# A change to a kernel

A Trainium2 kernel in raw Bass. Each change is traced through the code before it is run; then its result is given, and at the end why.

## The inputs

From the reference program:

~~~python
D_MODEL = 1024
BATCH = 1
SEQ = 512
DEPTH = 1
HEAD_DIM = 64
A_HEADS = 8
A_KV = 2
A_GROUP = A_HEADS // A_KV
A_WINDOW = 128
B_HEADS = 8
B_KV = 2
B_GROUP = B_HEADS // B_KV
CMP_LEN = 32
CMP_STRIDE = 16
CMP_HIDDEN = 256
SLC_LEN = 64
SLC_TOPK = 16
B_WINDOW = 512
Q_BLOCK = 128
REL_BUCKETS = 32
REL_MAX_EXACT = 16
REL_MAX_DIST = 128
PEER_HEADS = 8
PEER_KEYS = 128
PEER_EXPERTS = PEER_KEYS * PEER_KEYS
PEER_QDIM = 256
PEER_HALF = PEER_QDIM // 2
PEER_TOPK = 16
PEER_CHUNK = 128
PLE_DIM = 256
EPS = 1e-6
A_QW = A_HEADS * HEAD_DIM
A_KVW = A_KV * HEAD_DIM
B_QW = B_HEADS * HEAD_DIM
B_KVW = B_KV * HEAD_DIM
IN_SPLIT_SIZES = (A_QW, A_KVW, A_KVW, B_QW, B_KVW, B_KVW, B_KVW, B_KVW, B_KVW, B_KVW, 3 * B_HEADS, 2 * D_MODEL)
IN_COLS = sum(IN_SPLIT_SIZES)
kernel_name = "hybrid_swa_nsa_peer_block"
_drawn_inputs = setup_inputs
def setup_inputs(seed: int = 0) -> dict:
    key = jax.random.key(seed)
    ks = jax.random.split(key, 32)
    f32 = jnp.float32
    def nrm(k, shape, scale):
        return jax.random.normal(k, shape, f32) * scale
    L, D = DEPTH, D_MODEL
    return {
        'x': nrm(ks[0], (BATCH, SEQ, D), 1.0),
        'p': nrm(ks[1], (DEPTH, BATCH, SEQ, PLE_DIM), 1.0),
        'g_mix': 1.0 + nrm(ks[2], (L, D), 0.05),
        'w_in': nrm(ks[3], (L, D, IN_COLS), D ** -0.5),
        'a_sink': nrm(ks[4], (L, A_KV, A_GROUP), 0.5),
        'rel_bias': nrm(ks[5], (REL_BUCKETS, A_HEADS + B_HEADS), 0.5),
        'cmp_pos': nrm(ks[6], (L, CMP_LEN, HEAD_DIM), 0.1),
        'cmp_k_w1': nrm(ks[7], (L, CMP_LEN * HEAD_DIM, CMP_HIDDEN), (CMP_LEN * HEAD_DIM) ** -0.5),
        'cmp_k_w2': nrm(ks[8], (L, CMP_HIDDEN, HEAD_DIM), CMP_HIDDEN ** -0.5),
        'cmp_v_w1': nrm(ks[9], (L, CMP_LEN * HEAD_DIM, CMP_HIDDEN), (CMP_LEN * HEAD_DIM) ** -0.5),
        'cmp_v_w2': nrm(ks[10], (L, CMP_HIDDEN, HEAD_DIM), CMP_HIDDEN ** -0.5),
        'w_up_a': nrm(ks[11], (L, A_QW, D), A_QW ** -0.5),
        'w_up_b': nrm(ks[12], (L, B_QW, D), B_QW ** -0.5),
        'w_o': nrm(ks[13], (L, D, D), D ** -0.5),
        'g_ffn': 1.0 + nrm(ks[14], (L, D), 0.05),
        'peer_wq': nrm(ks[15], (L, D, PEER_HEADS * PEER_QDIM), D ** -0.5),
        'peer_k1': nrm(ks[16], (L, PEER_KEYS, PEER_HALF), PEER_HALF ** -0.5),
        'peer_k2': nrm(ks[17], (L, PEER_KEYS, PEER_HALF), PEER_HALF ** -0.5),
        'peer_u': nrm(ks[18], (L, PEER_EXPERTS, D), D ** -0.5),
        'peer_v': nrm(ks[19], (L, PEER_EXPERTS, D), 0.5),
        'g_ple': 1.0 + nrm(ks[20], (L, D), 0.05),
        'w_ple_gate': nrm(ks[21], (L, D, D), D ** -0.5),
        'w_ple': nrm(ks[22], (L, PLE_DIM, D), PLE_DIM ** -0.5),
        'g_final': 1.0 + nrm(ks[23], (D,), 0.05),
    }
def setup_inputs(seed=0):
    import zlib
    import numpy as np
    out = dict(_drawn_inputs(seed))
    spreads = {}
    factors = {'a_sink': 6.374, 'g_ple': 6.548}
    for name, (base, spread) in spreads.items():
        noise = np.random.default_rng([zlib.crc32(name.encode()), seed]).standard_normal(out[name].shape)
        drawn = base * np.exp(spread * noise) if base else spread * noise
        out[name] = __import__('jax').numpy.asarray(drawn.astype(out[name].dtype))
    for name, factor in factors.items():
        out[name] = (out[name] * factor).astype(out[name].dtype)
    return out
~~~

## The kernel

This version passes the check below. Parts that the changes do not touch are left out, as marked.

~~~python
import math
from contextlib import ExitStack
import numpy as np
import concourse.bass as bass
from concourse import mybir
D = 1024
S = 512
P = 128
TILES = S // P
KC = D // P
HALF = 512
DH = 64
HEADS = 8
# ... lines 14 to 17 left out
NCMP = S // CMP_STRIDE - CMP_LEN // CMP_STRIDE + 1
LPAIR = CMP_LEN // 2
PK = 128
PH = 8
TK = 16
# ... lines 23 to 27 left out
RUNS = [(0, 1, 16), (1, 1, 8), (2, 1, 5), (3, 1, 4), (4, 1, 3), (5, 3, 2), (8, 8, 1)]
NCAND = sum(na * nb for _, na, nb in RUNS)
LOW_RUNS = [(0, 1, 0, 8), (1, 1, 0, 4), (2, 2, 0, 2), (4, 4, 0, 1)]
HIGH_RUNS = [(0, 1, 8, 16), (1, 1, 4, 8), (2, 1, 2, 5), (3, 1, 2, 4), (4, 1, 1, 3), (5, 3, 1, 2), (8, 8, 0, 1)]
NLOW = sum(na * (b1 - b0) for _, na, b0, b1 in LOW_RUNS)
ROW_LEN = [nb for _, na, nb in RUNS for _ in range(na)]
ROW_START = [sum(ROW_LEN[:r]) for r in range(TK)]
PICK_ORDER = [h * TK + k for h0, h1, k0 in ((0, 4, 0), (4, 8, 0), (0, 8, 8)) for h in range(h0, h1)
              for k in range(k0, k0 + 8)]
# ... lines 37 to 47 left out
B_WQ1 = B_WO1 + KC
NBLK = B_WQ1 + 2 * PH
NPACK = B_UP1 + 2 * PH
RING = 5
SLOTS = 8
NG = 2
DT = (TILES - NG) * P
CHUNKS = PK
SRING = 4
WGRP = 4
WG = DT // WGRP
FIRST_MIX = 62
TURN_AT = 59
# ... lines 61 to 66 stand in the diff
    width = S + P
    out = np.zeros((BUCKETS + 1, width), np.float32)
    for y in range(width):
        dist = y - (P - 1)
        if dist < 0:
            out[BUCKETS, y] = 1.0
            continue
        b = dist
        if dist >= MAX_EXACT:
            b = MAX_EXACT + int(math.log(dist / MAX_EXACT) / math.log(MAX_DIST / MAX_EXACT) * (BUCKETS - MAX_EXACT))
            b = min(b, BUCKETS - 1)
        out[b, y] = 1.0
    return out
def build(nc, a, out):
    f32, i32, u32 = mybir.dt.float32, mybir.dt.int32, mybir.dt.uint32
    ALU, ACT, AX = mybir.AluOpType, mybir.ActivationFunctionType, mybir.AxisListType
    V, T, A, G = nc.vector, nc.tensor, nc.scalar, nc.gpsimd
    ctx = ExitStack()
    with ctx:
        def sb(name, shape, dt=f32):
            return ctx.enter_context(nc.sbuf_tensor(name, shape, dt))
        def sem(name):
            return ctx.enter_context(nc.semaphore(name))
# ... lines 90 to 97 left out
        eidx = sb("eidx", [P, NG * COLS], i32)
        gate = sb("gate", [P, NG * COLS])
        stat = sb("stat", [P, 64])
        dots = sb("dots", [P, NG, COLS])
        wts = sb("wts", [P, NG, COLS])
        relb = sb("relb", [BUCKETS + 1, 2 * HEADS])
        epsc = sb("epsc", [P, 1])
        candno = sb("candno", [P, NCAND])
        late_gelu = sb("late_gelu", [P, LATE, DT])
        ARENA = 50176
        ar = sb("arena", [P, ARENA])
        def place(start, shape, dt=None):
            n = int(np.prod(shape))
            assert start + n <= ARENA, (start, shape)
# ... lines 112 to 114 left out
            if len(shape) == 2:
                v = v.rearrange("p (a b) -> p a b", a=shape[0])
            if len(shape) == 3:
                v = v.rearrange("p (a b c) -> p a b c", a=shape[0], b=shape[1])
# ... lines 119 to 128 left out
        slots = [place(SL + i * D, [D])[0] for i in range(SLOTS - 2)] + [xs[:, t, :] for t in range(NG, TILES)]
        assert SL + (SLOTS - 2) * D <= XS
        mix_rows = sum(STEP_ROWS[s % len(STEP_ROWS)] for s in range(WG + 1))
        early_sums = EARLY_DOTS + mix_rows - NG * COLS
        low_slots = NG * COLS + -(-early_sums // SLOTS) * SLOTS
        vslots = slots[:SLOTS - 2] + [place(H2 + i * D, [D])[0] for i in range(2)]
        def row_slot(n):
            return (slots if n < low_slots else vslots)[n % SLOTS]
# ... lines 137 to 162 left out
        s12_0, _ = place(2048, [2 * PH, PK])
        s12_1, _ = place(4096, [2 * PH, PK])
# ... lines 165 to 170 left out
        for t in range(2, TILES):
            v, ra = place(ra, [2 * PH, PK])
            s12.append(v)
        assert ra == 64 * DT + KC * S
        hn = [None] * TILES
        for t in (2, 3, 0):
            hn[t], ra = place(ra, [D])
        scr = hn[0]
        vals, idxu = [None] * 2, [None] * 2
        for par in range(2):
            vals[par], ra = place(ra, [2 * PH, TK])
            idxu[par], ra = place(ra, [2 * PH, TK], u32)
        idxf, ra = place(ra, [2 * PH, TK])
        cand, ra = place(ra, [PH, NCAND])
        crest, ra = place(ra, [PH, NCAND])
        cidx, ra = place(ra, [PH, NCAND])
        assert ra <= 112 * DT
        hn[1], _ = place(120 * DT, [D])
# ... lines 189 to 192 left out
        posf, ra = place(ra, [PH, TK])
        esel, ra = place(ra, [PH, TK])
# ... lines 195 to 204 left out
        assert ha == XS + NG * D
# ... lines 206 to 216 left out
        psum = ctx.enter_context(nc.psum_tensor("psum", [P, 8, HALF], f32))
        ps = [psum[:, i, :] for i in range(8)]
        dot_rows = [psum[:, 2 * t:2 * t + 2, :].rearrange("p a b -> p (a b)") for t in range(NG)]
# ... lines 220 to 227 left out
        rdram = nc.dram_tensor("bias_rows", (2 * HEADS, S + P), f32, kind="Internal").ap()
# ... lines 229 to 237 left out
        rows_normed = sem("rows_normed")
        rows_turned = sem("rows_turned")
# ... lines 240 to 262 left out
        probs_turned = sem("probs_turned")
        turned_out_act = sem("turned_out_act")
        turned_out_dve = sem("turned_out_dve")
        values_added = sem("values_added")
        heads_out = sem("heads_out")
        gate_made = sem("gate_made")
        gate_out = sem("gate_out")
        gate_sig = sem("gate_sig")
        up_made = sem("up_made")
        merged = sem("merged")
        wo_ready = sem("wo_ready")
        wo_added = sem("wo_added")
        query_ready = sem("query_ready")
# ... lines 276 to 281 stand in the diff
        row_gathered = [sem(f"row_gathered{b}") for b in range(SLOTS)]
        row_used = sem("row_used")
        rows_stashed = sem("rows_stashed")
        rows_back = sem("rows_back")
        stream_loaded = [sem(f"stream_loaded{i}") for i in range(SRING)]
        split_ready = sem("split_ready")
        dense_gates_ready = sem("dense_gates_ready")
        picks_turned = sem("picks_turned")
        picks_out = sem("picks_out")
        dense_scores = sem("dense_scores")
        dense_gelu = sem("dense_gelu")
        hot1_ready = sem("hot1_ready")
        hot2_apart = sem("hot2_apart")
# ... lines 295 to 303 left out
        dot_rows_ready = sem("dot_rows_ready")
# ... lines 305 to 326 left out
        for n_, rh_, br_ in BATCH:
            PAIRS.append(PAIRS[-1] + len(key_tiles(n_, br_)))
# ... lines 329 to 348 left out
            if b < B_WO1:
                return query_ready, (b - B_WQ0) // 2 + 1
            if b < B_WQ1:
                return (wo_block_used, KC + b - B_WO1) if b < B_WQ1 - 1 else (wo_ready, 8)
            return query_ready, PH + (b - B_WQ1) // 2 + 1
        def packed(b):
            if b < B_UP1:
                return b
            if b < B_WQ0:
                return B_UP0 + b - B_UP1
            if b < B_WO1:
                return B_UP1 + b - B_WQ0
            if b < B_WQ1:
# ... lines 362 to 367 stand in the diff
        FIRST_TAIL = 80
        ORDER = (0, 2, 3, 1)
        TURN_BANK = (2, 6, 2, 6)
        EMBED = (0, 4, 0, 4)
        block = ctx.enter_context(nc.Block())
        @block.sync
        def _(sp):
            for t in range(TILES):
                sp.dma_start(xs[:, t, :], a["x"][t * P:(t + 1) * P, :]).then_inc(x_loaded[t], 16)
            sp.dma_start(small[:, :], a["small"]).then_inc(consts_loaded, 16)
            sp.dma_start(relb[0:BUCKETS, :], a["rel_bias"]).then_inc(rel_loaded, 16)
            sp.dma_start(hot[:, :], a["hot"]).then_inc(rel_loaded, 16)
            for b in range(NBLK):
# ... lines 381 to 383 left out
                if b == RING - 1:
# ... lines 385 to 387 left out
                    for h in range(2 * HEADS):
                        w = 2 * P if h < HEADS else S
                        dst = biasA[:, h, :] if h < HEADS else biasB[:, h - HEADS, :]
                        src = bass.AP(tensor=rdram.tensor, offset=h * (S + P), ap=[[1, P], [1, w]])
                        sp.dma_start(dst, src).then_inc(bias_tiles_loaded, 16)
# ... lines 393 to 399 left out
            for i in range(2 * CHUNKS):
# ... lines 401 to 404 left out
                src = a["ut"][i, :, :] if i < CHUNKS else a["vd"][i - CHUNKS, :, :]
                sp.dma_start(stream[:, i % SRING, :], src).then_inc(stream_loaded[i % SRING], 16)
                if i == CHUNKS + SRING - 1:
                    sp.wait_ge(mix_made, WG)
                    for t in range(NG):
                        sp.dma_start(xs[:, t, :], xdram[t, :, :]).then_inc(rows_back, 16)
                if i == CHUNKS + FIRST_TAIL:
                    sp.wait_ge(row_used, low_slots)
                    for t in range(NG, TILES):
                        sp.dma_start(xs[:, t, :], xdram[t, :, :]).then_inc(rows_back, 16)
                piece, off = divmod(i - CHUNKS - TAIL_W, 4)
                if off == 0 and 0 <= piece < KC:
                    sp.wait_ge(values_made, 4 * piece + 4)
                    sp.dma_start(wpg[:, piece, :], a["w_pg"][:, piece, :]).then_inc(consts_loaded, 16)
                if off == 0 and KC <= piece < KC + 2:
# ... lines 420 to 432 left out
        def _(pool):
            G.memset(epsc[:, :], EPS).then_inc(pool_consts_set, 1)
            G.iota(iota[:, :], pattern=[[1, P]], base=0, channel_multiplier=0,
                   allow_small_or_imprecise_dtypes=True).then_inc(pool_consts_set, 1)
            G.memset(ident[:, :], 0.0).then_inc(pool_consts_set, 1)
            G.memset(cmask, 0.0).then_inc(pool_consts_set, 1)
            pool.wait_ge(pool_consts_set, 4)
            G.affine_select(out=ident[:, :], in_=ident[:, :], compare_op=ALU.not_equal, fill=1.0, base=0,
                            pattern=[[-1, P]], channel_multiplier=1).then_inc(pool_consts_set, 1)
            G.affine_select(out=cmask, in_=cmask, compare_op=ALU.is_ge, fill=NEG, base=-(CMP_LEN - 1),
                            pattern=[[P, TILES], [-CMP_STRIDE, NCMP]], channel_multiplier=1).then_inc(pool_consts_set, 1)
            for i, (n, rh, br) in enumerate(BATCH):
                w = NCMP if br == CMP else P * len(key_tiles(n, br))
                pool.wait_ge(scale_ready, i + 1)
                for r in range(REP):
                    last = G.tensor_scalar(sw[:, i % 3, r, 0:w], sw[:, i % 3, r, 0:w],
                                           scl[:, i, r:r + 1], None, ALU.mult)
                last.then_inc(probs_ready, 1)
            def gather(n):
                values, k = divmod(n, NG * COLS)
                col = k // COLS * COLS + PICK_ORDER[k % COLS]
                if n == 0:
                    pool.wait_ge(merged, 2 * KC)
                    pool.wait_ge(experts_known, 1)
                if n == 4 * 8:
                    pool.wait_ge(experts_known, 3)
                if n == COLS:
                    pool.wait_ge(experts_known, 4)
                if n == SLOTS - 2:
                    pool.wait_ge(rows_stashed, 16 * TILES)
                    pool.wait_ge(rows_normed, 2 * TILES)
                if n >= SLOTS:
                    pool.wait_ge(row_used, n - SLOTS + 1)
                if low_slots <= n < low_slots + SLOTS and n % SLOTS >= SLOTS - 2:
                    pool.wait_ge(dense_scores, CHUNKS)
# ... lines 468 to 475 stand in the diff
            def after(ins):
                nac[0] += 1
                ins.then_inc(act_step, 1)
                act.wait_ge(act_step, nac[0])
            act.wait_ge(pool_consts_set, 1)
            def norm_rows(t, col, sq):
                after(A.activation(sq[t], xs[:, t, :], ACT.Square, accum_out=stat[:, col + t:col + t + 1]))
            def first_root(t):
                A.activation(stat[:, 4 + t:5 + t], stat[:, t:t + 1], ACT.Sqrt, scale=1.0 / D,
                             bias=epsc[:, :]).then_inc(rms_ready, 1)
            A.activation(stat[:, 63:64], epsc[:, :], ACT.Sqrt)
            for t in (0, 2):
# ... lines 488 to 496 left out
            for k in range(KC):
                act.wait_ge(rows_turned, k + 1)
                A.activation(hT[:, k, :], ps[k][:, :], ACT.Copy, scale=gmix[:, k:k + 1]).then_inc(hT_ready, 1)
            for j in range(11):
                act.wait_ge(proj_ready, j + 1)
                q = j < 4 or 5 <= j < 9
                A.activation(qk[:, j, :], ps[j % 8], ACT.Copy, scale=SCALE if q else 1.0).then_inc(proj_out, 1)
            for t in range(TILES):
                act.wait_ge(proj_ready, ZT + t + 1)
                A.activation(vn[:, t, :], ps[(ZT + t) % 8][:, 0:NAT_COLS], ACT.Copy).then_inc(proj_out, 1)
            act.wait_ge(proj_out, 11 + TILES)
            for t in range(TILES):
                last = A.activation(gsig[:, t, :], vn[:, t, 384:408], ACT.Sigmoid)
            last.then_inc(proj_out, 1)
            for kv in range(2):
                act.wait_ge(cmp_hidden_ready, kv + 1)
                for hb in range(2):
                    last = A.activation(gT[:, kv, hb, :], hidden(kv, hb), ACT.Gelu_apprx_tanh)
                last.then_inc(cmp_gelu_ready, 1)
            def pt_evac(i):
                n, rh, br = BATCH[i]
                rowsn = NCMP if br == CMP else P
                for q in range(PAIRS[i], PAIRS[i + 1]):
                    if q % 2 == 0:
# ... lines 521 to 523 left out
                        A.activation(pts[0:rowsn, q % 4, :], ps[5 + q % 2][0:rowsn, :], ACT.Copy).then_inc(turned_out_act, 1)
            for i in range(len(BATCH) + 2):
                if i >= 2:
                    pt_evac(i - 2)
                if i < len(BATCH):
# ... lines 529 to 531 left out
                    if br == SWA:
                        A.activation(esk[:, i, :], esk[:, i, :], ACT.Exp)
                    for r in range(REP):
                        last = A.activation(sw[:, i % 3, r, 0:w], sw[:, i % 3, r, 0:w], ACT.Exp,
                                            bias=nm[:, i, r:r + 1], accum_out=den[:, i, r:r + 1])
                    last.then_inc(exp_ready, 1)
                    if i % 2:
                        m, j = divmod(i // 2, 2)
                        act.wait_ge(gate_made, i // 2 + 1)
                        A.activation(gz[:, :, m, j * HT:(j + 1) * HT], ps[4].rearrange("p (h n) -> p h n", h=2),
                                     ACT.Copy).then_inc(gate_out, 1)
            act.wait_ge(gate_out, 2 * KC)
            for h in range(2):
                for m in range(0, KC, 2):
                    A.activation(gz[:, h, m:m + 2, :], gz[:, h, m:m + 2, :], ACT.Sigmoid).then_inc(gate_sig, 1)
            def peer_norm(t0, t1):
                for t in range(t0, t1):
                    act.wait_ge(wo_added, 2 * t + 2)
                    norm_rows(t, 8, hn)
                    A.activation(stat[:, 12 + t:13 + t], stat[:, 8 + t:9 + t], ACT.Sqrt, scale=1.0 / D,
                                 bias=epsc[:, :]).then_inc(rms_ready, 1)
            def turned_evac(h2T, h):
                for b in range(4):
                    act.wait_ge(rows_turned, KC + 4 * h + b + 1)
                    A.activation(h2T[:, 2 * b:2 * b + 2, :], ps[4 * h + b].rearrange("p (a b) -> p a b", a=2),
                                 ACT.Copy).then_inc(hT_ready, 1)
            def query_evac(h, p):
                act.wait_ge(query_ready, PH * h + p + 1)
                A.activation(qT[:, 2 * p:2 * p + 2, :], ps[4 + p % 2].rearrange("p (a b) -> p a b", a=2),
                             ACT.Copy).then_inc(query_out, 1)
            def score_evac(h, p):
                act.wait_ge(keyscores_ready, PH * h + p + 1)
                for t in range(2):
                    A.activation(s12[2 * h + t][:, 2 * p:2 * p + 2, :],
                                 ps[6 + p % 2][:, t * 2 * PK:(t + 1) * 2 * PK].rearrange("p (a b) -> p a b", a=2),
                                 ACT.Copy).then_inc(keyscores_out, 1)
# ... lines 568 to 573 left out
            def gate_exp(t):
                act.wait_ge(gate_args_ready, t + 1)
                A.activation(gdif[:, t, :], gdif[:, t, :], ACT.Exp).then_inc(gate_exps_ready, 1)
            def tail_norm(o):
                t = ORDER[o]
                act.wait_ge(sum_out, o + 1)
                A.activation(tjunk, xs[:, t, :], ACT.Square, accum_out=stat[:, 16 + t:17 + t]).then_inc(tail_rms, 1)
                act.wait_ge(tail_rms, 2 * o + 1)
                A.activation(stat[:, 32 + t:33 + t], stat[:, 16 + t:17 + t], ACT.Sqrt, scale=1.0 / D, bias=epsc[:, :]).then_inc(tail_rms, 1)
            def tail_gate(o):
                t = ORDER[o]
                act.wait_ge(tail_rrms, o + 1)
                for c in range(2):
                    act.wait_ge(tail_gate_made, 2 * o + c + 1)
                    A.activation(tsig[:, o % 2, c * HALF:(c + 1) * HALF], ps[TURN_BANK[o] + c], ACT.Sigmoid,
                                 scale=stat[:, 36 + t:37 + t]).then_inc(tail_gate_ready, 1)
            def tail_last_norm(o):
                t = ORDER[o]
                act.wait_ge(tail_added, o + 1)
                A.activation(tjunk, xs[:, t, :], ACT.Square, accum_out=stat[:, 20 + t:21 + t]).then_inc(final_rms, 1)
                act.wait_ge(final_rms, 2 * o + 1)
                A.activation(stat[:, 40 + t:41 + t], stat[:, 20 + t:21 + t], ACT.Sqrt, scale=1.0 / D, bias=epsc[:, :]).then_inc(final_rms, 1)
            peer_norm(0, 2)
# ... lines 597 to 602 stand in the diff
            gate_exp(1)
            def gelu_dots(t):
                act.wait_ge(row_used, COLS * (t + 1))
                A.activation(dots[:, t, :], dots[:, t, :], ACT.Gelu_apprx_tanh).then_inc(gelu_ready, 1)
            def dense_activate(c):
                late = WGRP * groups_before(c)
                sc = chunk_scores(c)
                act.wait_ge(dense_scores, c + 1)
                if late:
                    if c - LATE > FIRST_MIX:
                        act.wait_ge(late_applied, c - LATE - FIRST_MIX)
                    last = A.activation(late_gelu[:, c % LATE, 0:late], sc[:, 0:late], ACT.Gelu_apprx_tanh)
                if late < DT:
                    last = A.activation(mixed[:, c, late:DT], sc[:, late:DT], ACT.Gelu_apprx_tanh)
                last.then_inc(dense_gelu, 1)
            def copy_mix(g):
                c0 = first_copied(g)
                act.wait_ge(mix_made, g + 1)
                A.activation(mixed[:, c0:CHUNKS, WGRP * g:WGRP * (g + 1)],
                             mix_bank(g).rearrange("p (j c) -> p c j", j=WGRP)[:, c0:CHUNKS, :],
                             ACT.Copy).then_inc(mix_copied, 1)
            def part_hots(g):
                if g >= 2:
                    act.wait_ge(mix_made, g - 1)
                for j in range(WGRP):
                    tok = WGRP * g + j
                    last = A.activation(hot2[:, g % 2, j, :], iota[:, :], ACT.Abs, scale=-1.0,
                                        bias=pickT[:, 1, tok:tok + 1])
                last.then_inc(hot2_apart, 1)
            def gate_hots(g):
                act.wait_ge(hot2_apart, g + 1)
                for j in range(WGRP):
                    tok = WGRP * g + j
                    last = A.activation(hot2[:, g % 2, j, :], hot2[:, g % 2, j, :], ACT.Relu,
                                        scale=pickT[:, 3, tok:tok + 1], bias=pickT[:, 2, tok:tok + 1])
                last.then_inc(hot2_gated, 1)
            for c in range(CHUNKS):
                if c == 8:
                    act.wait_ge(experts_known, 3)
                if c == TURN_AT:
                    act.wait_ge(picks_turned, 2)
                    A.activation(pickT[:, 0:2, :], ps[4].rearrange("p (a b) -> p a b", a=2), ACT.Copy).then_inc(picks_out, 1)
                    A.activation(pickT[:, 2, :], ps[5][:, 0:DT], ACT.Copy).then_inc(picks_out, 1)
                    A.activation(pickT[:, 3, :], ps[5][:, 0:DT], ACT.Copy, scale=-1.0).then_inc(picks_out, 1)
# ... lines 647 to 678 left out
        def _(dve):
            ndv = [0]
            def after(ins):
                ndv[0] += 1
                ins.then_inc(dve_step, 1)
                dve.wait_ge(dve_step, ndv[0])
            V.memset(relb[BUCKETS:BUCKETS + 1, :], NEG).then_inc(mask_row_set, 1)
            def first_square(t):
                dve.wait_ge(x_loaded[t], 16)
                V.tensor_tensor_reduce(out=early[:, t, :], in0=xs[:, t, :], in1=xs[:, t, :], scale=1.0, scalar=0.0,
                                       op0=ALU.mult, op1=ALU.add, accum_out=stat[:, t:t + 1]).then_inc(squares_ready, 1)
            def first_norm(t):
                dve.wait_ge(rms_ready, t + 1)
                after(V.reciprocal(stat[:, 24 + t:25 + t], stat[:, 4 + t:5 + t]))
                V.tensor_scalar(early[:, t, :], xs[:, t, :], stat[:, 24 + t:25 + t], None, ALU.mult).then_inc(rows_normed, 1)
# ... lines 694 to 700 left out
            after(V.tensor_copy(rbias[0:2 * HEADS, HALF:S + P], ps[7][0:2 * HEADS, 0:P]))
            V.memset(rbias[0:HEADS, 2 * P - 1:S + P], NEG).then_inc(bias_rows_out, 1)
            dve.wait_ge(pool_consts_set, 6)
            off = 0
            for a0, na, b0, b1 in LOW_RUNS + HIGH_RUNS:
                for x in range(na):
                    start = ROW_START[a0 + x]
                    V.tensor_copy(candno[:, off:off + b1 - b0], iota[:, start + b0:start + b1])
                    off += b1 - b0
            for kv in range(2):
                j = 11 + kv
                dve.wait_ge(proj_ready, j + 1)
                for g in range(GROUPS):
                    src = ps[j % 8][g * DH:(g + 1) * DH, :]
                    for par in range(2):
                        v = bass.AP(tensor=src.tensor, offset=src.offset + par,
                                    ap=[list(src.ap[0]), [2, LPAIR], [CMP_STRIDE, NCMP]])
                        pos = posT[g * DH:(g + 1) * DH, par:CMP_LEN:2].unsqueeze(2).broadcast_to([DH, LPAIR, NCMP])
                        V.tensor_tensor(cm[par * DH:(par + 1) * DH, kv, :, g * NCMP:(g + 1) * NCMP], v, pos,
                                        ALU.add).then_inc(windows_ready, 1)
# ... lines 721 to 730 left out
            def scores(i):
# ... lines 732 to 734 left out
                if br == CMP:
                    dve.wait_ge(scores_ready, 4 * i + 4)
                    src = psum[:, 0:2, 0:2 * NCMP].rearrange("p g (r c) -> p g r c", r=2)
                    mask = cmask[:, n, :].unsqueeze(1).unsqueeze(1).broadcast_to([P, 2, 2, NCMP])
                    dst = sw[:, i % 3, :, 0:NCMP].rearrange("p (g r) c -> p g r c", g=2)
                    V.tensor_tensor(dst, src, mask, ALU.add).then_inc(scores_biased, 4)
                    dve.wait_ge(scores_biased, 4 * i + 4)
                    after(V.tensor_reduce(mx[:, i, :], sw[:, i % 3, :, 0:NCMP], AX.X, ALU.max))
                    V.tensor_scalar(nm[:, i, :], mx[:, i, :], NEG / 10, -1.0, ALU.max, ALU.mult).then_inc(max_ready, 1)
                    return
                w = P * len(key_tiles(n, br))
                for j in range(4):
# ... lines 747 to 751 left out
                    V.tensor_tensor_reduce(out=sw[:, i % 3, u, 0:w], in0=ps[j][:, 0:w], in1=bias,
                                           scale=1.0, scalar=sink[:, h:h + 1] if br == SWA else NEG,
                                           op0=ALU.add, op1=ALU.max, accum_out=mx[:, i, u:u + 1]).then_inc(scores_biased, 1)
                dve.wait_ge(scores_biased, 4 * i + 4)
                ins = V.tensor_scalar(nm[:, i, :], mx[:, i, :], -1.0, None, ALU.mult)
                if br == SWA:
                    after(ins)
                    ins = V.tensor_tensor(by_group(esk[:, i, :]), heads_of(sink, rh), by_group(nm[:, i, :]), ALU.add)
                ins.then_inc(max_ready, 1)
            def row_scales(i):
                n, rh, br = BATCH[i]
                dve.wait_ge(exp_ready, i + 1)
                if br == SWA:
                    after(V.tensor_tensor(den[:, i, :], den[:, i, :], esk[:, i, :], ALU.add))
                after(V.tensor_scalar(den[:, i, :], den[:, i, :], 1e-30, None, ALU.max))
# ... lines 767 to 769 left out
                after(V.reciprocal(rcp[:, i, :], den[:, i, :]))
                k = {CMP: 0, SLC: 1, WIN: 2}[br]
                V.tensor_tensor(by_group(scl[:, i, :]), by_group(rcp[:, i, :]),
                                heads_of(gsig[:, n, k * HEADS:(k + 1) * HEADS], rh), ALU.mult).then_inc(scale_ready, 1)
# ... lines 774 to 804 left out
            def merge(h, m):
# ... lines 806 to 808 left out
                after(V.tensor_tensor(gz[:, h, m, :], gz[:, h, m, :], ps[4 + m % 4], ALU.mult))
                V.tensor_tensor(mT[:, m, h * HT:(h + 1) * HT], gz[:, h, m, 0:HT], gz[:, h, m, HT:2 * HT],
                                ALU.add).then_inc(merged, 1)
            def add_mixer(t):
                for c in range(2):
                    dve.wait_ge(wo_ready, 2 * t + c + 1)
                    V.tensor_tensor(xs[:, t, c * HALF:(c + 1) * HALF], xs[:, t, c * HALF:(c + 1) * HALF],
                                    ps[2 * (t % 2) + c][:, :], ALU.add).then_inc(wo_added, 1)
            def peer_norm(t0, t1):
                for t in range(t0, t1):
                    dve.wait_ge(rms_ready, TILES + t + 1)
                    after(V.reciprocal(stat[:, 28 + t:29 + t], stat[:, 12 + t:13 + t]))
                    V.scalar_tensor_tensor(hn[t], xs[:, t, :], stat[:, 28 + t:29 + t], gffn,
                                           ALU.mult, ALU.mult).then_inc(rows_normed, 1)
# ... lines 823 to 833 left out
            def top_of_halves(h, p):
                dve.wait_ge(keyscores_out, 2 * (PH * h + p) + 2)
                rest = scratch(2 * h).rearrange("p (j n) -> p j n", n=PK)
                rows = [(vals[t], idxu[t], s12[2 * h + t], 2 * p + x, 2 * t + x) for t in range(2) for x in range(2)]
                for v, i, sc, j, r in rows:
                    last = V.max(v[:, j, 0:8], sc[:, j, :])
                after(last)
                for v, i, sc, j, r in rows:
                    V.max_index(i[:, j, 0:8], v[:, j, 0:8], sc[:, j, :])
                    last = V.match_replace(rest[:, r, :], v[:, j, 0:8], sc[:, j, :], -3e38)
                after(last)
                for v, i, sc, j, r in rows:
                    last = V.max(v[:, j, 8:16], rest[:, r, :])
# ... lines 847 to 860 stand in the diff
                        d = dst[:, :, off:off + na * nb].rearrange("p h (x y) -> p h x y", x=na)
                        last = V.tensor_tensor(d, src[:, :, 0, a0:a0 + na].unsqueeze(3).broadcast_to([P, PH, na, nb]),
                                               src[:, :, 1, b0:b1].unsqueeze(2).broadcast_to([P, PH, na, nb]), ALU.add)
                        off += na * nb
                after(last)
            def top_pairs(t):
                for h in range(PH):
                    last = V.max(tops[:, h, 0:8], cand[:, h, :])
                after(last)
                for h in range(PH):
                    V.max_index(posu[:, h, 0:8], tops[:, h, 0:8], cand[:, h, :])
                    last = V.match_replace(crest[:, h, :], tops[:, h, 0:8], cand[:, h, :], -3e38)
                after(last)
                for h in range(PH):
                    last = V.max(tops[:, h, 8:16], crest[:, h, :])
                after(last)
                for h in range(PH):
                    V.max_index(posu[:, h, 8:16], tops[:, h, 8:16], crest[:, h, :])
                V.tensor_tensor(gdif[:, t, :].rearrange("p (h k) -> p h k", h=PH), tops,
                                tops[:, :, 0:1].broadcast_to([P, PH, TK]), ALU.subtract).then_inc(gate_args_ready, 1)
                dve.wait_ge(gate_args_ready, t + 1)
                after(V.tensor_copy(posf, posu))
            def number_experts(t, h0, h1, k0, n):
                nh = h1 - h0
                eq = scratch(t)[:, 0:nh * 8 * n].rearrange("p (h k c) -> p h k c", h=nh, k=8)
                shape = [P, nh, 8, n]
                after(V.tensor_tensor(eq, candno[:, 0:n].unsqueeze(1).unsqueeze(1).broadcast_to(shape),
# ... lines 888 to 893 stand in the diff
                number_experts(t, 2 * pair, 2 * pair + 2, 8, NCAND)
            def publish(t, h0, h1, k0, k1):
                V.tensor_copy(eidx[:, t * COLS:(t + 1) * COLS].rearrange("p (h k) -> p h k", h=PH)[:, h0:h1, k0:k1],
                              esel[:, h0:h1, k0:k1]).then_inc(experts_known, 1)
            def split(t):
                e = esel.rearrange("p h k -> p (h k)")
                i1, i2 = first[:, t - NG, :], second[:, t - NG, :]
                after(V.tensor_scalar(i1, e, 1.0 / PK, -(PK - 1) / (2 * PK), ALU.mult, ALU.add))
                after(V.tensor_scalar(i1, i1, 12582912.0, -12582912.0, ALU.add, ALU.add))
                V.scalar_tensor_tensor(i2, i1, -float(PK), e, ALU.mult, ALU.add).then_inc(split_ready, 1)
                dve.wait_ge(split_ready, t - NG + 1)
            def gates(t):
                gd = gdif[:, t, :].rearrange("p (h k) -> p h k", h=PH)
                to = gate[:, t * COLS:(t + 1) * COLS] if t < NG else gateD[:, t - NG, :]
                dve.wait_ge(gate_exps_ready, t + 1)
                after(V.tensor_reduce(gsum, gd, AX.X, ALU.add))
                after(V.reciprocal(grec, gsum))
                last = V.tensor_tensor(to.rearrange("p (h k) -> p h k", h=PH), gd,
                                       grec.unsqueeze(2).broadcast_to([P, PH, TK]), ALU.mult)
                if t < NG:
                    after(last)
# ... lines 915 to 920 left out
            def tail_turned(o):
                for c in range(2):
                    dve.wait_ge(tail_turned_pe, 2 * o + c + 1)
                    V.tensor_tensor(tT[:, o % 2, 4 * c:4 * c + 4, :], ps[TURN_BANK[o] + c].rearrange("p (a b) -> p a b", a=4),
                                    gple[:, 4 * c:4 * c + 4].unsqueeze(2).broadcast_to([P, 4, P]), ALU.mult).then_inc(tail_lhs_ready, 1)
            def tail_add(o):
                t = ORDER[o]
                dve.wait_ge(tail_embed_made, o + 1)
                for c in range(2):
                    dve.wait_ge(tail_gate_ready, 2 * o + c + 1)
                    last = V.tensor_tensor(tsig[:, o % 2, c * HALF:(c + 1) * HALF], tsig[:, o % 2, c * HALF:(c + 1) * HALF],
                                           ps[EMBED[o] + c], ALU.mult)
                after(last)
                V.tensor_tensor(xs[:, t, :], xs[:, t, :], tsig[:, o % 2, :], ALU.add).then_inc(tail_added, 1)
            def tail_out(o):
                t = ORDER[o]
                dve.wait_ge(final_rms, 2 * o + 2)
                after(V.reciprocal(stat[:, 44 + t:45 + t], stat[:, 40 + t:41 + t]))
                V.scalar_tensor_tensor(xs[:, t, :], xs[:, t, :], stat[:, 44 + t:45 + t], gfin,
                                       ALU.mult, ALU.mult).then_inc(tile_done, 1)
            def add_dense(t):
                if t == NG:
# ... lines 943 to 946 left out
                for c in range(2):
                    b = VALUE_BANK[t - NG] + c
                    last = V.tensor_tensor(xs[:, t, c * HALF:(c + 1) * HALF], xs[:, t, c * HALF:(c + 1) * HALF], ps[b],
                                           ALU.add)
# ... lines 951 to 955 left out
            number_low(0, 0)
# ... lines 957 to 960 left out
            number_low(0, 1)
            for pair in range(4):
                number_high(0, pair)
            publish(0, 4, 8, 0, 8)
            publish(0, 0, 8, 8, 16)
            def dot(t, k):
                n = t * COLS + k
                col = PICK_ORDER[k]
                dve.wait_ge(row_gathered[n % SLOTS], 16 * (n // SLOTS + 1))
                V.tensor_tensor_reduce(out=row_slot(n), in0=dot_rows[t], in1=row_slot(n),
                                       scale=1.0, scalar=0.0, op0=ALU.mult, op1=ALU.add,
                                       accum_out=dots[:, t, col:col + 1]).then_inc(row_used, 1)
            def weigh(t):
                dve.wait_ge(gelu_ready, t + 1)
                V.tensor_tensor(wts[:, t, :], dots[:, t, :], gate[:, t * COLS:(t + 1) * COLS],
                                ALU.mult).then_inc(weights_ready, 1)
                dve.wait_ge(weights_ready, t + 1)
            early_sum = psum[:, 0:2, :].rearrange("p a b -> p (a b)")
            def sum_early(k):
                n = NG * COLS + k
                w = wts[:, 0, PICK_ORDER[k]:PICK_ORDER[k] + 1]
                dve.wait_ge(row_gathered[n % SLOTS], 16 * (n // SLOTS + 1))
                dve.wait_ge(row_used, n)
                if k == 0:
                    V.tensor_scalar(early_sum, row_slot(n), w, None, ALU.mult).then_inc(row_used, 1)
                    return
                V.scalar_tensor_tensor(early_sum, row_slot(n), w, early_sum, ALU.mult, ALU.add).then_inc(row_used, 1)
            def accumulate(t, k):
                n = (NG + t) * COLS + k
                w = wts[:, t, PICK_ORDER[k]:PICK_ORDER[k] + 1]
                k0 = 0 if t else early_sums
                row = row_slot(n)
                dve.wait_ge(row_gathered[n % SLOTS], 16 * (n // SLOTS + 1))
                if k == k0 + 1:
                    V.tensor_scalar(odd, row, w, None, ALU.mult).then_inc(row_used, 1)
                    return
                to = odd if (k - k0) % 2 else xs[:, t, :] if t else early_sum
                dve.wait_ge(row_used, n if k == k0 else n - 1)
                V.scalar_tensor_tensor(to, row, w, to, ALU.mult, ALU.add).then_inc(row_used, 1)
            def close(t):
                dve.wait_ge(row_used, (NG + t + 1) * COLS)
                if t == 0:
                    dve.wait_ge(rows_back, 16 * NG)
                    after(V.tensor_tensor(xs[:, t, :], xs[:, t, :], early_sum, ALU.add))
                V.tensor_tensor(xs[:, t, :], xs[:, t, :], odd, ALU.add).then_inc(sum_out, 1)
            def apply_mix(g):
# ... lines 1007 to 1010 left out
                V.tensor_tensor(at, at, mix_bank(g).rearrange("p (j c) -> p c j", j=WGRP)[:, 0:c0, :],
                                ALU.mult).then_inc(mix_applied, 1)
            def apply_late(c):
                late = WGRP * groups_before(c)
                if late == 0:
                    return
                dve.wait_ge(dense_gelu, c + 1)
                dve.wait_ge(mix_copied, groups_before(c))
                V.tensor_tensor(mixed[:, c, 0:late], mixed[:, c, 0:late], late_gelu[:, c % LATE, 0:late],
                                ALU.mult).then_inc(late_applied, 1)
            def later_top(t, step):
                if step == 0:
                    pair_up(t)
# ... lines 1024 to 1037 stand in the diff
                        split(t)
            def make_hots(g):
                if g >= 2:
                    dve.wait_ge(mix_made, g - 1)
# ... lines 1042 to 1050 stand in the diff
                if off >= TOP_UNITS:
                    step = -1
                if 0 <= step < 5:
                    later_top(1, step)
                if 5 <= step < 13:
                    top_of_halves(1, step - 5)
                if 13 <= step < 18:
                    later_top(2, step - 13)
                if 18 <= step < 23:
                    later_top(3, step - 18)
                if k == 40:
                    gates(0)
                    gates(1)
# ... lines 1064 to 1066 left out
            def take_row(n):
                if n < NG * COLS:
                    dot(*divmod(n, COLS))
                    return
                if n == NG * COLS:
                    weigh(0)
                sum_early(n - NG * COLS)
# ... lines 1074 to 1126 left out
        def _(pe):
# ... lines 1128 to 1132 left out
            for t in range(TILES):
                pe.wait_ge(rows_normed, t + 1)
                for k in range(KC):
                    last = T.transpose(ps[k][:, t * P:(t + 1) * P], early[:, t, k * P:(k + 1) * P], ident[:, :])
                    if t == TILES - 1:
                        last.then_inc(rows_turned, 1)
# ... lines 1139 to 1287 left out
            def project_out(h):
                b0 = B_WO1 if h else B_WO0
                pe.wait_ge(merged, KC * (h + 1))
                for k in range(KC):
                    arrive(b0 + k)
                    for t in range(2):
                        for c in range(2):
                            last = T.matmul(ps[2 * t + c], mT[:, k, (2 * h + t) * P:(2 * h + t + 1) * P],
                                            blk(b0 + k)[:, c * HALF:(c + 1) * HALF], start=(k == 0), stop=(k == KC - 1))
# ... lines 1297 to 1300 left out
            def turn(h):
                for t in range(2):
                    pe.wait_ge(rows_normed, TILES + 2 * h + t + 1)
                    for b in range(4):
                        for kk in range(2):
                            k = 2 * b + kk
                            last = T.transpose(ps[4 * h + b][:, (2 * kk + t) * P:(2 * kk + t + 1) * P],
                                               hn[2 * h + t][:, k * P:(k + 1) * P], ident[:, :])
                        if t:
                            last.then_inc(rows_turned, 1)
            def scores(h, p):
# ... lines 1312 to 1314 left out
                for t in range(2):
                    for jj in range(2):
                        last = T.matmul(ps[6 + p % 2][:, (2 * t + jj) * PK:(2 * t + jj + 1) * PK],
# ... lines 1318 to 1382 left out
            def turn_picks():
                pe.wait_ge(split_ready, 2)
# ... lines 1385 to 1449 left out
def lay_out(i):
# ... lines 1451 to 1479 left out
    small = np.concatenate([
        f["g_mix"][0].reshape(KC, P).T, f["g_ple"][0].reshape(KC, P).T, np.concatenate([pos, pos]),
        np.broadcast_to(f["a_sink"][0].reshape(1, HEADS), (P, HEADS)),
# ... lines 1483 to 1485 left out
    return {
# ... lines 1487 to 1491 left out
        "g_ffn": np.broadcast_to(f["g_ffn"][0][None], (P, D)),
        "g_final": np.broadcast_to(f["g_final"][None], (P, D)),
# ... lines 1494 to 1498 left out
        "ut": f["peer_u"][0].reshape(PK, PK, KC, P).transpose(1, 3, 2, 0).reshape(PK, P, D),
        "vd": f["peer_v"][0].reshape(PK, PK, D).transpose(1, 0, 2),
    }
def kernel(**inputs):
# ... lines 1503 to 1506 left out
    for name, v in lay_out(inputs).items():
        v = np.ascontiguousarray(v)
        arrays[f"in_{name}"] = v
        aps[name] = nc.dram_tensor(f"in_{name}", v.shape, mybir.dt.from_np(v.dtype), kind="ExternalInput").ap()
# ... lines 1511 to 1514 left out
~~~

## The check

Each version is built for the chip and then run in the instruction-level simulator with its race detector on. The run must end, and the outputs must be finite and agree with the reference within bounds. A version can fail by a data race, a semaphore race, a deadlock, NaN or inf, wrong values, a read of memory that it has not written, or a refusal by the build. The simulator fills memory that was never written with NaN and refuses most reads of bytes that still belong to an earlier tile.

## Change 1, to the kernel above

~~~diff
--- before.py
+++ after.py
@@ -61,6 +61,10 @@
 EARLY_DOTS = 120
 STEP_ROWS = (2, 2, 3)
 TOP_UNITS = 23
+TOP_STEPS = 5
+FIRST_STEP = {1: 0, 2: 13, 3: 18}
+DOT_OF_STEP = [-(-108 * s // TOP_UNITS) + 2 for s in range(TOP_UNITS)]
+CHAINS = 6
 LATE = 4
 HT = 2 * P
 def bucket_onehot():
@@ -276,6 +280,11 @@
         query_out = sem("query_out")
         keyscores_ready = sem("keyscores_ready")
         keyscores_out = sem("keyscores_out")
+        halves_known = sem("halves_known")
+        numbers_step = sem("numbers_step")
+        numbers_made = sem("numbers_made")
+        matches_found = sem("matches_found")
+        matches_numbered = sem("matches_numbered")
         gate_args_ready = sem("gate_args_ready")
         gate_exps_ready = sem("gate_exps_ready")
         experts_known = sem("experts_known")
@@ -362,6 +371,15 @@
                 return B_WO0 + b - B_WO1
             return B_UP1 + b - B_WQ1
         VALUE_BANK = (6, 4)
+        def chain(c):
+            if c < 2:
+                return 4 * c, 4 * c + 4, 0, NLOW
+            return 2 * c - 4, 2 * c - 2, 8, NCAND
+        match_rooms = (hn[0], hn[2], hn[3])
+        def matches(t, c):
+            h0, h1, k0, n = chain(c)
+            room = match_rooms[(CHAINS * (t - 1) + c) % 3]
+            return room[:, 0:(h1 - h0) * 8 * n].rearrange("p (h k c) -> p h k c", h=h1 - h0, k=8)
         def hidden(kv, hb):
             return ps[((1, 2), (7, 5))[kv][hb]][:, 0:GROUPS * NCMP]
         TAIL_W = 20
@@ -468,8 +486,46 @@
                 G.indirect_dma_start(out=row_slot(n), out_offset=None, in_=a["v"] if values else a["u"],
                                      in_offset=bass.IndirectOffsetOnAxis(ap=eidx[:, col:col + 1], axis=0)
                                      ).then_inc(row_gathered[n % SLOTS], 16)
+            def number_pairs(t):
+                steps = 2 * (t - 1)
+                if t == 1:
+                    pool.wait_ge(experts_known, 3)
+                if t == 2:
+                    pool.wait_ge(experts_known, 4)
+                    pool.wait_ge(halves_known, 1)
+                if t == 3:
+                    pool.wait_ge(split_ready, 1)
+                G.tensor_copy(idxf, idxu[t % 2]).then_inc(numbers_step, 1)
+                pool.wait_ge(numbers_step, steps + 1)
+                i4 = idxf.rearrange("p (h s) k -> p h s k", s=2)
+                G.tensor_scalar(i4[:, :, 0, :], i4[:, :, 0, :], float(PK), None, ALU.mult).then_inc(numbers_step, 1)
+                pool.wait_ge(numbers_step, steps + 2)
+                off = 0
+                for a0, na, b0, b1 in LOW_RUNS + HIGH_RUNS:
+                    nb = b1 - b0
+                    d = cidx[:, :, off:off + na * nb].rearrange("p h (x y) -> p h x y", x=na)
+                    last = G.tensor_tensor(d, i4[:, :, 0, a0:a0 + na].unsqueeze(3).broadcast_to([P, PH, na, nb]),
+                                           i4[:, :, 1, b0:b1].unsqueeze(2).broadcast_to([P, PH, na, nb]), ALU.add)
+                    off += na * nb
+                last.then_inc(numbers_made, 1)
+            def number_matches(t, c):
+                h0, h1, k0, n = chain(c)
+                eq = matches(t, c)
+                pool.wait_ge(numbers_made, t)
+                pool.wait_ge(matches_found, CHAINS * (t - 1) + c + 1)
+                G.tensor_tensor(eq, eq, cidx[:, h0:h1, 0:n].unsqueeze(2).broadcast_to([P, h1 - h0, 8, n]),
+                                ALU.mult).then_inc(matches_numbered, 1)
             for n in range(2 * NG * COLS):
                 gather(n)
+                for t in range(1, TILES):
+                    step = FIRST_STEP[t]
+                    after_low, after_high = [DOT_OF_STEP[step + x] + SLOTS for x in (2, 3)]
+                    if n == (SLOTS - 1 if t == 1 else DOT_OF_STEP[step - 1] + SLOTS):
+                        number_pairs(t)
+                    if after_low <= n < after_low + 3:
+                        number_matches(t, n - after_low)
+                    if after_high <= n < after_high + 3:
+                        number_matches(t, 3 + n - after_high)
         @block.scalar
         def _(act):
             nac = [0]
@@ -597,6 +653,9 @@
             turned_evac(h2T0, 0)
             heads_evac(0)
             peer_norm(2, 4)
+            for t in range(NG):
+                act.wait_ge(rows_normed, TILES + NG)
+                A.activation(dot_rows[t], hn[t], ACT.Copy).then_inc(dot_rows_ready, 1)
             turned_evac(h2T1, 1)
             heads_evac(1)
             gate_exp(0)
@@ -847,14 +906,21 @@
                 after(last)
                 for v, i, sc, j, r in rows:
                     last = V.max_index(i[:, j, 8:16], v[:, j, 8:16], rest[:, r, :])
-                after(last)
+                if h and p == PH - 1:
+                    last.then_inc(halves_known, 1)
+                    dve.wait_ge(halves_known, 1)
+                else:
+                    after(last)
             def pair_up(t):
-                after(V.tensor_copy(idxf, idxu[t % 2]))
-                i4 = idxf.rearrange("p (h s) k -> p h s k", s=2)
                 v4 = vals[t % 2].rearrange("p (h s) k -> p h s k", s=2)
-                after(V.tensor_scalar(i4[:, :, 0, :], i4[:, :, 0, :], float(PK), None, ALU.mult))
                 whole = [(a0, na, 0, nb) for a0, na, nb in RUNS]
-                for src, dst, runs in ((v4, cand, whole), (i4, cidx, LOW_RUNS + HIGH_RUNS)):
+                sums = [(v4, cand, whole)]
+                if t == 0:
+                    after(V.tensor_copy(idxf, idxu[0]))
+                    i4 = idxf.rearrange("p (h s) k -> p h s k", s=2)
+                    after(V.tensor_scalar(i4[:, :, 0, :], i4[:, :, 0, :], float(PK), None, ALU.mult))
+                    sums.append((i4, cidx, LOW_RUNS + HIGH_RUNS))
+                for src, dst, runs in sums:
                     off = 0
                     for a0, na, b0, b1 in runs:
                         nb = b1 - b0
@@ -888,6 +954,16 @@
                                       posf[:, h0:h1, k0:k0 + 8].unsqueeze(3).broadcast_to(shape), ALU.is_equal))
                 after(V.tensor_tensor(eq, eq, cidx[:, h0:h1, 0:n].unsqueeze(2).broadcast_to(shape), ALU.mult))
                 after(V.tensor_reduce(esel[:, h0:h1, k0:k0 + 8], eq, AX.X, ALU.add))
+            def find_matches(t, c):
+                h0, h1, k0, n = chain(c)
+                shape = [P, h1 - h0, 8, n]
+                V.tensor_tensor(matches(t, c), candno[:, 0:n].unsqueeze(1).unsqueeze(1).broadcast_to(shape),
+                                posf[:, h0:h1, k0:k0 + 8].unsqueeze(3).broadcast_to(shape),
+                                ALU.is_equal).then_inc(matches_found, 1)
+            def sum_matches(t, c):
+                h0, h1, k0, n = chain(c)
+                dve.wait_ge(matches_numbered, CHAINS * (t - 1) + c + 1)
+                after(V.tensor_reduce(esel[:, h0:h1, k0:k0 + 8], matches(t, c), AX.X, ALU.add))
             def number_low(t, half):
                 number_experts(t, 4 * half, 4 * half + 4, 0, NLOW)
             def number_high(t, pair):
@@ -1024,14 +1100,15 @@
                 if step == 1:
                     top_pairs(t)
                 if step == 2:
-                    number_low(t, 0)
-                    number_low(t, 1)
+                    for c in range(3):
+                        find_matches(t, c)
                 if step == 3:
-                    number_high(t, 0)
-                    number_high(t, 1)
+                    for c in range(3):
+                        sum_matches(t, c)
+                        find_matches(t, c + 3)
                 if step == 4:
-                    number_high(t, 2)
-                    number_high(t, 3)
+                    for c in range(3, CHAINS):
+                        sum_matches(t, c)
                     if t < NG:
                         publish(t, 0, PH, 0, TK)
                     else:
@@ -1042,9 +1119,8 @@
                 V.tensor_tensor(hot1[:, g % 2, :, :], iota[:, :].unsqueeze(1).broadcast_to([P, WGRP, P]),
                                 pickT[:, 0, WGRP * g:WGRP * (g + 1)].unsqueeze(2).broadcast_to([P, WGRP, P]),
                                 ALU.is_equal).then_inc(hot1_ready, 1)
-            for t in range(NG):
-                V.tensor_copy(dot_rows[t], hn[t]).then_inc(dot_rows_ready, 1)
             dve.wait_ge(dot_rows_ready, NG)
+            dve.wait_ge(rows_turned, KC + 8)
             for k in range(EARLY_DOTS):
                 dot(0, k)
                 step, off = divmod((k - 2) * TOP_UNITS, 108)
~~~

### Trace

1. Hunks in order.
- Constants: `TOP_STEPS`, `FIRST_STEP`, `DOT_OF_STEP`, `CHAINS`.
- Five new semaphores.
- `chain`, `match_rooms` (hn[0], hn[2], hn[3]) and `matches`.
- Pool: `number_pairs` (reads idxu, writes idxf and cidx) and `number_matches` (reads cidx, rewrites a room), placed between gathers.
- ACT: `dot_rows[t]` (PSUM banks 0-3) copied from hn[0], hn[1] before `turned_evac(h2T1, 1)`.
- DVE: `top_of_halves` may raise `halves_known`; `pair_up` makes idxf and cidx only for t = 0; new `find_matches` and `sum_matches`; `later_top` uses them.
- DVE: the dot_rows copies go, and a wait on `rows_turned` of KC + 8 comes.

2. Shapes. NLOW = 8+4+4+4 = 20, NCAND = 16+8+5+4+3+6+8 = 50. Chains 0 and 1 take 4·8·20 = 640 floats. Chains 2 to 5 are heads 0-2, 2-4, 4-6, 6-8, each 2·8·50 = 800. A room is 1024 floats, so each fits. The low candidates stand first in both candno and cidx (`LOW_RUNS + HIGH_RUNS`), so `0:n` picks matching entries. Each output `esel[:, h0:h1, k0:k0 + 8]` is covered once: two low halves and four high pairs.

3. Does the ACT copy into banks 0-3 hit a live bank? `turn(0)` fills ps[0..3], and ACT itself empties them in `turned_evac(h2T0, 0)`. `project_out(1)` then writes ps[0..3], and `add_mixer(2)`, `add_mixer(3)` read them. ACT's `peer_norm(2, 4)` waits `wo_added` at 2·3+2 = 8, the last of those reads, just before the copy. `turn(1)` uses banks 4-7, queries 4-5 and key scores 6-7. The bank choice of the dense scores is in unprinted lines. PSUM collisions go by bank and quadrant, as the Trainium skill's PSUM page states; on printed lines the banks have no other owner here.

4. Is hn[0], hn[1] valid and unchanged then? DVE writes them with `rows_normed` counts 5 and 6, and ACT waits `TILES + NG` = 6. `norm_rows` for tiles 2, 3 writes only hn[2], hn[3]. `scr = hn[0]` raises a question: might `scratch(0)` in `top_of_halves(0, p)` overwrite hn[0] early? The body of `scratch` is left out, but the removed `V.tensor_copy(dot_rows[t], hn[t])` stood after all of tile 0's numbering, so hn[0] had to survive until there. An fp32 ACT write to PSUM is legal. DVE's first `dot` follows `dve.wait_ge(dot_rows_ready, NG)`, so the data moved to another engine keeps its wait.

5. Rooms' earlier readers. hn[0] is read by ACT (closed by `dot_rows_ready` 2) and by PE in `turn(0)`. hn[2], hn[3] are read by PE in `turn(1)`. `rows_turned` counts KC, then 4 per turn, since only `if t:` increments: KC+8 at the end. The new DVE wait closes all of them.

6. Rooms' later owners. hn[2] begins at 64·256 + 8·512 = 20480, which in the arena is chunk 80 if `mixed` starts at 0; hn[0] ends at 23552, chunk 92. Could `dense_activate` write there while Pool is multiplying? At c = 59 ACT waits `picks_turned` 2, and `turn_picks` begins with `pe.wait_ge(split_ready, 2)`. That is `split(3)`, after every `sum_matches`, each of which waited for `matches_numbered`. Chunks 80 to 91 come later. Other overlays of these bytes are in unprinted lines.

7. Pool input for t = 1. It waits `experts_known` 3. The two printed publishes close tile 0 and `publish(1)` must give 4, since `n == COLS` waits 4; one earlier publish is unprinted. So at 3 all DVE reads of idxf and cidx for tile 0 are over, and idxu[1] from `top_of_halves(0, ...)` is finished. Does `top_of_halves(1, ...)` overwrite idxu[1] under the Pool copy? It runs at step 5 and later. Step 3 has already waited `matches_numbered` ≥ 1, which Pool raises after `pool.wait_ge(numbers_made, t)`. The overwrite therefore comes later.

8. t = 2 waits `experts_known` 4 and `halves_known` 1. The latter is raised only for h = 1, p = 7, on the last max_index, so both parities of idxu are complete. t = 3 waits `split_ready` 1, i.e. tile 2's sums are finished, so cidx may be replaced; idxu[1] has stood since `halves_known`. `numbers_step` waits are 1, 2, then 3, 4, then 5, 6, matching two increments per call. The two dependent steps have explicit waits, as the Trainium skill's GPSIMD page wants across cores; here every core also reads only its own partitions. `numbers_made` sits on the last add, and each core takes its shares in order.

9. Gather schedule against DVE, t = 1. `DOT_OF_STEP` = 2, 7, 12, 17, 21 for steps 0 to 4, the k at which the loop's divmod first reaches each step. Pool calls `number_pairs(1)` after gather 7, which needs no `row_used`. Low matches come after gathers 20, 21, 22; gather 20 waits `row_used` 13, so dot 12 is done and step 2 follows with no Pool wait. Step 3 stands after dot 17 and needs gather 22's turn, whose `row_used` is 15: met. High matches come after gathers 25, 26, 27, waiting `row_used` 18, 19, 20; step 4 stands after dot 21. No cycle.

10. Inside step 3: sum 0, find 3, sum 1, find 4, sum 2, find 5. Pool's `number_matches(1, 3)` needs `matches_found` 4, raised by find 3 once sum 0 is past. Sums 0, 1, 2 need only numbers 1 to 3, already issued. Find 3 reuses room 0 after `after(V.tensor_reduce(...))` on sum 0. Rooms repeat modulo 3, so none is reused earlier.

11. t = 2: steps 12, 15, 16, 17 fall at dots 59, 73, 78, 82. Pairs come after gather 67 (`row_used` 60, dot 59 done); low after 81 to 83; high after 86 to 88. Step 16 needs gather 83, `row_used` 76 < 79. Step 17 needs gather 88, `row_used` 81 < 83. t = 3: pairs after gather 90 (`row_used` 83, dot 82 done, then step 17's split). Steps 20, 21, 22 fall at dots 96, 101, 106; low 104 to 106, high 109 to 111. Step 21 needs `row_used` 99 < 102; step 22 needs 104 < 107. All lie below EARLY_DOTS = 120.

12. Other neighbours. posf is rewritten only in the next `top_pairs`, after find 5 was consumed through `matches_numbered`. `publish` and `split` read esel after the sum's `after`. `top_of_halves(1, p)` scratch, if it is hn[0], lies in steps 5 to 12, when no match is live: tile 1 ended at step 4 and tile 2's find starts at step 15. The Pool operands are all SBUF, with at most three free dimensions and fp32 arithmetic apart from the u32-to-fp32 copy. Products are 0 or 1 times a number below 16384, exact and finite.

13. Weighing. No fault is found. The riskiest new access is Pool's read of idxu[1] and rewrite of cidx beside DVE; `experts_known` 3 before it and `dve.wait_ge(matches_numbered, ...)` after it close it. Next is ACT's early write of banks 0-3, closed by `wo_added` 8. The remaining doubt lies in unprinted placements and PE banks. The version is expected to pass.

Verdict before the run: it passes the check (chance of passing: 86 in 100).

### Result

The version passed the check.

## Why change 1 passed

A near version failed with a data race:

~~~text
RaceCondition: Single-core race (core 0)
WRITE(arena) without proper synchronization with prior op READ(arena) which is PE instruction #1237, but this WRITE is only synchronized with PE instructions through #1236.
Prior Instruction I-9967 :  PE Matmult wait:S[rows_normed]>=7 out=[dt.float32@psum_set+2048:[[4096, 128], [1, 128]]] in=[dt.float32@ident_set:[[128, 128], [1, 128]], dt.float32@arena_set+20480:[[50176, 128], [1, 128]]] start_tensor_calc=True stop_tensor_calc=True is_transpose=True tile_size=(128, 128) tile_position=(0, 0) 
[cut]
~~~

From that version to this one:

~~~diff
--- before.py
+++ after.py
@@ -512,4 +512,5 @@
                 h0, h1, k0, n = chain(c)
                 eq = matches(t, c)
+                pool.wait_ge(numbers_made, t)
                 pool.wait_ge(matches_found, CHAINS * (t - 1) + c + 1)
                 G.tensor_tensor(eq, eq, cidx[:, h0:h1, 0:n].unsqueeze(2).broadcast_to([P, h1 - h0, 8, n]),
@@ -1120,4 +1121,5 @@
                                 ALU.is_equal).then_inc(hot1_ready, 1)
             dve.wait_ge(dot_rows_ready, NG)
+            dve.wait_ge(rows_turned, KC + 8)
             for k in range(EARLY_DOTS):
                 dot(0, k)
~~~

The weakest place is the new use of `hn[2]` and `hn[3]` as match rooms. `turn(1)` has PE transpose them, and `find_matches(1, 1)` overwrites room (6·0 + 1) % 3 = 1, which is `hn[2]`. `dot_rows_ready` does not order the two: ACT raises it after copying `hn[0]` and `hn[1]`, before `turned_evac(h2T1, 1)`. Key-score waits for h = 1 come only at step 5, after tile 1's matching at steps 2 to 4.

`dve.wait_ge(rows_turned, KC + 8)` closes it. `turn(0)` and `turn(1)` each raise the semaphore four times after the first KC, so KC + 8 means the last transpose is done.

The near version lacked that line. Its message names a PE transpose waiting `rows_normed` at 7 (TILES + 2 + 1), reading arena offset 20480 = 64·256 + 8·512, the start of `hn[2]`, into bank 4: the first transpose of `turn(1)`. The writer is unnamed; likely it is `find_matches(1, 1)`.

The other restored line, `pool.wait_ge(numbers_made, t)`, is not tied to that message. Its separate effect was not run.

The deciding rule, that a write must be ordered after another engine's read, is the message's; the skill says engines synchronize only through semaphores.

On a chip. No chip run of this version is shown, and a pass in the simulator leaves that open.

The trace in hindsight. The forecast was right. Step 5 decided it: it named PE's reads of `hn[2]` and `hn[3]` in `turn(1)` and closed them with KC+8, the line the near version lacked. The final weighing ranked `idxu[1]`, `cidx` and banks 0-3 as riskiest, while the near run broke at the rooms. Steps 3, 4, 6, 7 and 12 rested partly on left-out lines: bank choice, `scratch`, the start of `mixed`, an unprinted publish. The pass settles those doubts for the simulator only. The dot and gather numbers recount correctly: steps 2, 3, 4 at dots 12, 17, 21, and the tightest waits are 20 < 22 for tile 1's step 4 and 81 < 83 for tile 2's step 17; tile 3's 99 < 102 and 104 < 107 also hold.

To carry over. When a change reuses a buffer as scratch on one engine, list every other engine's earlier reads of those bytes, and check that an awaited count covers the last of them rather than a neighbouring buffer's read.
